# A change to a kernel

A Trainium2 kernel in Tile for eight cores. Each change is traced through the code before it is run; then its result is given, and at the end why.

## The inputs

From the reference program:

~~~python
D_MODEL = 1024
BATCH = 1
SEQ = 256
DEPTH = 1
HEAD_DIM = 64
N_FOX_HEADS = D_MODEL // 128
N_DIFF_HEADS = D_MODEL // 256
DIFF_V_DIM = 2 * HEAD_DIM
FOX_WIDTH = N_FOX_HEADS * HEAD_DIM
DIFF_QK_WIDTH = N_DIFF_HEADS * 2 * HEAD_DIM
DIFF_WIDTH = N_DIFF_HEADS * DIFF_V_DIM
MIX_WIDTH = FOX_WIDTH + DIFF_WIDTH
FOX_Q0 = 0
FOX_K0 = FOX_Q0 + FOX_WIDTH
FOX_V0 = FOX_K0 + FOX_WIDTH
FOX_F0 = FOX_V0 + FOX_WIDTH
DIFF_Q0 = FOX_F0 + N_FOX_HEADS
DIFF_K0 = DIFF_Q0 + DIFF_QK_WIDTH
DIFF_V0 = DIFF_K0 + DIFF_QK_WIDTH
IN_WIDTH = DIFF_V0 + DIFF_WIDTH
BLOCK_Q = 128
NUM_BUCKETS = 32
MAX_DISTANCE = 128
N_EXPERTS = 32
TOP_K = 4
D_FF = D_MODEL
SWIGLU_ALPHA = 1.702
SWIGLU_LIMIT = 7.0
MOE_BLOCK = 256
PLE_DIM = 256
NORM_EPS = 1e-6
NEG_INF = -1e30
kernel_name = 'hybrid_fox_diffattn_moe_ple'
_drawn_inputs = setup_float32
def setup_float32(seed: int = 0) -> dict:
    key = jax.random.key(0)
    ks = jax.random.split(key, 26)
    f32 = jnp.float32
    nrm = lambda k, shape, s: jax.random.normal(k, shape, f32) * s
    gain = lambda k, shape: 1.0 + 0.02 * jax.random.normal(k, shape, f32)
    return {
        'x': nrm(ks[0], (BATCH, SEQ, D_MODEL), 1.0),
        'p': nrm(ks[1], (DEPTH, BATCH, SEQ, PLE_DIM), 1.0),
        'rel_bias': nrm(ks[2], (NUM_BUCKETS, N_DIFF_HEADS), 0.3),
        'g_attn': gain(ks[3], (DEPTH, D_MODEL)),
        'w_in': nrm(ks[4], (DEPTH, D_MODEL, IN_WIDTH), D_MODEL ** -0.5),
        'b_f': 3.0 + 0.5 * jax.random.normal(ks[5], (DEPTH, N_FOX_HEADS), f32),
        'g_fox_q': gain(ks[6], (DEPTH, HEAD_DIM)),
        'g_fox_k': gain(ks[7], (DEPTH, HEAD_DIM)),
        'g_diff_q': gain(ks[8], (DEPTH, HEAD_DIM)),
        'g_diff_k': gain(ks[9], (DEPTH, HEAD_DIM)),
        'lambda_q1': nrm(ks[10], (DEPTH, HEAD_DIM), 0.1),
        'lambda_k1': nrm(ks[11], (DEPTH, HEAD_DIM), 0.1),
        'lambda_q2': nrm(ks[12], (DEPTH, HEAD_DIM), 0.1),
        'lambda_k2': nrm(ks[13], (DEPTH, HEAD_DIM), 0.1),
        'g_subln': gain(ks[14], (DEPTH, DIFF_V_DIM)),
        'w_out': nrm(ks[15], (DEPTH, MIX_WIDTH, D_MODEL), MIX_WIDTH ** -0.5),
        'g_mlp': gain(ks[16], (DEPTH, D_MODEL)),
        'w_router': nrm(ks[17], (DEPTH, D_MODEL, N_EXPERTS), D_MODEL ** -0.5),
        'b_router': nrm(ks[18], (DEPTH, N_EXPERTS), 0.01),
        'w1': nrm(ks[19], (DEPTH, N_EXPERTS, D_MODEL, 2 * D_FF), D_MODEL ** -0.5),
        'b1': nrm(ks[20], (DEPTH, N_EXPERTS, 2 * D_FF), 0.01),
        'w2': nrm(ks[21], (DEPTH, N_EXPERTS, D_FF, D_MODEL), D_FF ** -0.5),
        'b2': nrm(ks[22], (DEPTH, N_EXPERTS, D_MODEL), 0.01),
        'g_ple': gain(ks[23], (DEPTH, D_MODEL)),
        'w_ple_gate': nrm(ks[24], (DEPTH, D_MODEL, D_MODEL), D_MODEL ** -0.5),
        'w_ple_proj': nrm(ks[25], (DEPTH, PLE_DIM, D_MODEL), PLE_DIM ** -0.5),
    }
def setup_float32(seed=0):
    import zlib
    import numpy as np
    out = dict(_drawn_inputs(seed))
    spreads = {}
    factors = {'g_fox_q': 5.014,
     'g_fox_k': 5.149,
     'lambda_q1': 6.816,
     'g_subln': 2.746,
     'b1': 8.0,
     'b2': 8.0,
     'g_ple': 200.0,
     'b_router': 2.892}
    for name, (base, spread) in spreads.items():
        noise = np.random.default_rng([zlib.crc32(name.encode()), seed]).standard_normal(out[name].shape)
        drawn = base * np.exp(spread * noise) if base else spread * noise
        out[name] = __import__('jax').numpy.asarray(drawn.astype(out[name].dtype))
    for name, factor in factors.items():
        out[name] = (out[name] * factor).astype(out[name].dtype)
    return out
def setup_inputs():
    return {k: jnp.asarray(v).astype(jnp.bfloat16) for k, v in setup_float32(0).items()}
~~~

## The kernel

This version passes the check below.

~~~python
import math
import ml_dtypes
import numpy as np
import concourse.bass as bass
from concourse import mybir
BF = mybir.dt.bfloat16
F32 = mybir.dt.float32
I32 = mybir.dt.int32
ACT = mybir.ActivationFunctionType
ALU = mybir.AluOpType
AX = mybir.AxisListType
EX = ("core_a", "core_b", "hbm")
GROUPS = [list(range(8))]
NEG = -1e30
EPS = 1e-6
W_BUFS = 14
ORDER = mybir.DependencyInfo(mybir.DependencyClass.NoSync, mybir.DependencyReason.SCHED_ONLY)
def input_shard_spec():
    return {
        "w_out": (None, None, EX),
        "w_router": (None, EX, None),
        "w1": (None, EX, None, None),
        "b1": (None, EX, None),
        "w2": (None, EX, None, None),
        "b2": (None, EX, None),
    }
def _bucket(n):
    n = max(n, 0)
    if n < 16:
        return n
    nf = np.float32(max(n, 1))
    v = np.log(nf / np.float32(16)).astype(np.float32) / np.float32(math.log(128 / 16)) * np.float32(16)
    return min(16 + int(v), 31)
def _consts():
    i = np.arange(128)
    ident = np.eye(128)
    anti = np.eye(128)[::-1]
    mask = np.where(i[None, :] <= i[:, None], 0.0, NEG)
    su = (i[:, None] < i[None, :]).astype(np.float64)
    ones = np.ones((128, 128))
    iota = np.tile(np.arange(256)[None, :], (128, 1)).astype(np.float64)
    si = np.zeros((128, 2, 32))
    for a in range(2):
        for t in range(16):
            si[t::16, a, a * 16 + t] = 1.0
    blk = (i[:, None] % 32 == i[None, :] % 32).astype(np.float64)
    oh = np.zeros((128, 384))
    for m in range(383):
        n = 255 - m
        if n >= 0:
            oh[_bucket(n), m] = 1.0
        else:
            oh[32, m] = NEG
    pack = np.concatenate([ident, anti, mask, su, ones, iota, si.reshape(128, 64), blk], axis=1)
    own = np.zeros((8, 128, 2, 32))
    for c in range(8):
        for o in range(32):
            own[c, 16 * c + o % 16, o // 16, o] = 1.0
    return pack.astype(ml_dtypes.bfloat16), oh[:33].astype(ml_dtypes.bfloat16), own.reshape(8, 128, 64).astype(ml_dtypes.bfloat16)
def kernel(tc, ins, outs):
    nc = tc.nc
    V, A, T, G, SP = nc.vector, nc.scalar, nc.tensor, nc.gpsimd, nc.sync
    PSUM = bass.MemoryType.PSUM
    out = outs[0]
    x, p_in, w_in = ins["x"][0], ins["p"][0, 0], ins["w_in"][0]
    w_out, w_rt = ins["w_out"][0], ins["w_router"][0]
    w1, b1, w2, b2 = ins["w1"][0], ins["b1"][0], ins["w2"][0], ins["b2"][0]
    pack_np, oh_np, own_np = _consts()
    oh_d = nc.inline_tensor(oh_np, name="coh")
    pack_d = nc.inline_tensor(pack_np, name="cpack")
    own_d = nc.inline_tensor(own_np, name="cown")
    CW = pack_np.shape[1]
    A.preload_act_table_set("natural_log_exp_and_others")
    import contextlib
    st = contextlib.ExitStack()
    with st:
        cst = st.enter_context(tc.sbuf_pool(name="cst", bufs=1))
        wst = st.enter_context(tc.sbuf_pool(name="wst", bufs=W_BUFS))
        dr = st.enter_context(tc.tile_pool(name="dr", bufs=1, space=bass.MemoryType.DRAM))
        st.enter_context(tc.manual_schedule())
        ck = cst.tile([128, CW], BF, name="ck")
        x_sb = cst.tile([128, 2, 1024], BF, name="x_sb")
        PK = [cst.tile([128, 8, 98], F32, name=f"PK{a}") for a in range(2)]
        RS = [cst.tile([128, 1024], BF, name=f"RS{a}") for a in range(2)]
        own = cst.tile([128, 2, 32], BF, name="own")
        identf = cst.tile([128, 128], F32, name="identf")
        blkf = cst.tile([128, 128], F32, name="blkf")
        onesf = cst.tile([128, 128], F32, name="onesf")
        VT = cst.tile([128, 24], F32, name="VT")
        b1g = cst.tile([128, 32], F32, name="b1g")
        b1l = cst.tile([128, 32], F32, name="b1l")
        b2s = cst.tile([4, 1024], BF, name="b2s")
        pp = cst.tile([128, 256], BF, name="pp")
        br_t = cst.tile([128, 32], BF, name="br_t")
        epst = cst.tile([128, 1], F32, name="epst")
        pT = cst.tile([128, 2, 32], BF, name="pT")
        wpj = cst.tile([128, 2, 1024], BF, name="wpj")
        p_sb = cst.tile([32, 256], BF, name="p_sb")
        zer = cst.tile([128, 256], BF, name="zer")
        rt = cst.tile([128, 2], F32, name="rt")
        rt1 = cst.tile([128, 2], F32, name="rt1")
        swi = [[cst.tile([128, 4, 256], BF, name=f"{n}_{b}") for n in "gls"] for b in range(2)]
        ident = ck[:, 0:128]
        anti = ck[:, 128:256]
        maskc = ck[:, 256:384]
        su = ck[:, 384:512]
        ones = ck[:, 512:640]
        iota = ck[:, 640:896]
        si = ck[:, 896:960].rearrange("p (a o) -> p a o", a=2)
        blk = ck[:, 960:1088]
        def rsqrt(dst, src, tmp, scale):
            A.activation(tmp, src, ACT.Ln, bias=epst[:], scale=scale)
            A.activation(dst, tmp, ACT.Exp, scale=-0.5)
        with tc.sbuf_pool(name="at", bufs=1) as at:
            wi = at.tile([128, 8, 577], BF, name="wi")
            MX = [at.tile([128, 8, 2, 128], BF, name=f"MX{a}") for a in range(2)]
            mixT = [at.tile([128, 2, 128], BF, name=f"mixT{a}") for a in range(2)]
            pk = [at.tile([128, 98], F32, name=f"pk{a}") for a in range(2)]
            VA = at.tile([8, 128], BF, name="VA")
            VR = at.tile([8, 128], BF, name="VR")
            VL = at.tile([16, 128], BF, name="VL")
            rel = at.tile([33, 1], BF, name="rel")
            oht = at.tile([33, 384], BF, name="oht")
            oh = oht[:]
            bf_t = at.tile([128, 1], BF, name="bf_t")
            lams = at.tile([1, 4, 64], BF, name="lams")
            wo = at.tile([128, 8, 128], BF, name="wo")
            wr_b = at.tile([128, 32], BF, name="wr_b")
            BR = at.tile([32, 256], BF, name="BR")
            zz = at.tile([128, 512], BF, name="zz")
            UO = at.tile([128, 256], F32, name="UO")
            V.memset(VR[:], 1.25)
            V.memset(zz[:], 0.0)
            V.memset(rel[32:33, :], 1.0)
            V.memset(epst[:], EPS)
            V.memset(onesf[:], 1.0)
            V.memset(UO[:, 128:256], 1.0)
            bd = at.tile([128, 128], BF, name="bd")
            V.memset(bd[:], 0.0)
            for i in range(2):
                V.memset(bd[i * 64:(i + 1) * 64, i * 64:(i + 1) * 64], 1.0)
            for a in range(2):
                V.memset(pk[a][:, 97:98], 0.0)
            A.dma_start(out=ck[:, 0:128], in_=pack_d[:, 0:128])
            A.dma_start(out=VA[:], in_=ins["g_attn"][0].rearrange("(k p) -> k p", p=128))
            A.dma_start(out=oht[:], in_=oh_d[:, :])
            A.dma_start(out=ck[:, 128:], in_=pack_d[:, 128:])
            wsrc = w_in.rearrange("(k p) n -> p k n", p=128)
            for r, nm in enumerate(("g_diff_q", "g_diff_k", "g_fox_q", "g_fox_k")):
                G.dma_start(out=VR[r:r + 1, :].rearrange("o (h d) -> o h d", h=2), in_=ins[nm][:, :].unsqueeze(1).to_broadcast([1, 2, 64]))
            for i, lam_ in enumerate(("lambda_q1", "lambda_k1", "lambda_q2", "lambda_k2")):
                G.dma_start(out=lams[:, i, :], in_=ins[lam_][:, :])
            g_pid = G.partition_id()
            G.dma_start(out=wi[:, :, 576:577], in_=wsrc[:, :, bass.ds(g_pid + 1536, 1)])
            for a in range(2):
                SP.dma_start(out=x_sb[:, a, :], in_=x[a * 128:(a + 1) * 128, :])
            sp_pid = SP.partition_id()
            v_pid = V.partition_id()
            sp_d = sp_pid // 2
            SP.dma_start(out=rel[0:32, :], in_=ins["rel_bias"][:, bass.ds(sp_d, 1)])
            sp_h = sp_pid % 2
            cols = [
                (0, 128, sp_d * 128 + 1544),
                (128, 128, sp_d * 128 + 2056),
                (256, 64, sp_pid * 64),
                (320, 64, sp_pid * 64 + 512),
                (384, 64, sp_pid * 64 + 1024),
                (448, 64, sp_pid * 64 + 2568),
                (512, 64, sp_d * 128 + 2632 - sp_h * 64),
            ]
            def wload(cs):
                for o, wd, off in cs:
                    SP.dma_start(out=wi[:, :, o:o + wd], in_=wsrc[:, :, bass.ds(off, wd)])
            wload(cols[0:2])
            SP.dma_start(out=VR[4:5, 64:128], in_=ins["g_subln"][:, bass.ds(sp_h * 64, 64)])
            SP.dma_start(out=VR[5:6, :], in_=ins["g_mlp"][:, bass.ds(sp_pid * 128, 128)])
            SP.dma_start(out=bf_t[:], in_=ins["b_f"][0, bass.ds(sp_pid, 1)].partition_broadcast(128))
            wload(cols[2:])
            for hf in range(2):
                SP.dma_start(out=wo[hf * 64:(hf + 1) * 64, :, :], in_=w_out[hf * 512:(hf + 1) * 512, :].rearrange("(r i) n -> i r n", i=64))
            stream = []
            w1t, w2t = {}, {}
            def load(t, src):
                for o, i_ in zip(t, src):
                    stream.append(SP.dma_start(out=o, in_=i_))
            for e in range(4):
                s1 = w1[e].rearrange("(k p) n -> p k n", p=128)
                for j in range(4):
                    w1t[e, j] = t = wst.tile([128, 2, 2048], BF, name="wt")
                    hs = [(i, slice(n * 1024, (n + 1) * 1024)) for i in range(2) for n in range(2)]
                    load([t[:, i, n] for i, n in hs], [s1[:, 2 * j + i, n] for i, n in hs])
                if e == 3:
                    load([wpj[:, k, :] for k in range(2)], [ins["w_ple_proj"][0][k * 128:(k + 1) * 128, :] for k in range(2)])
                s2 = w2[e].rearrange("(k p) n -> p k n", p=128)
                for j in range(2):
                    w2t[e, j] = t = wst.tile([128, 4, 1024], BF, name="wt")
                    load([t[:, i, :] for i in range(4)], [s2[:, 4 * j + i, :] for i in range(4)])
            Wg = []
            for j in range(2):
                t = wst.tile([128, 4, 1024], BF, name="wt")
                load([t[:, i, :] for i in range(4)], [ins["w_ple_gate"][0][(4 * j + i) * 128:(4 * j + i + 1) * 128, :] for i in range(4)])
                Wg.append(t)
            for i in range(4, len(stream)):
                tc.add_manual_dep(stream[i].ins, stream[i - 4].ins.name,
                                  mybir.DependencyInfo(mybir.DependencyClass.Sync, mybir.DependencyReason.DATA),
                                  reason="throttle")
            ss = at.tile([128, 2], F32, name="ss")
            lnt = at.tile([128, 2], F32, name="lnt")
            rx = at.tile([128, 2], F32, name="rx")
            erow = at.tile([1, 256], BF, name="erow")
            rbrow = at.tile([1, 384], BF, name="rbrow")
            rb_d = dr.tile([1, 384], BF, name="rb_d")
            H = at.tile([128, 256], BF, name="H")
            xh = at.tile([128, 8, 256], BF, name="xh")
            xl = at.tile([128, 8, 256], BF, name="xl")
            xoc = at.tile([128, 2, 128], BF, name="xoc")
            v_sb = [at.tile([128, 192], BF, name=f"v{a}") for a in range(2)]
            fl = at.tile([128, 2], F32, name="fl")
            ga = at.tile([128, 8], F32, name="ga")
            bff = at.tile([128, 1], F32, name="bff")
            sq = [at.tile([128, 256], BF, name=f"sq{c}") for c in range(3)]
            rr = [at.tile([128, 256], F32, name=f"rr{c}") for c in range(3)]
            lf = at.tile([128, 2], F32, name="lf")
            fa = at.tile([128, 2], F32, name="fa")
            fqT = at.tile([65, 256], F32, name="fqT")
            fkT = at.tile([65, 256], F32, name="fkT")
            dqT = at.tile([128, 256], F32, name="dqT")
            dkT = at.tile([128, 256], F32, name="dkT")
            lamn = at.tile([128, 1], F32, name="lamn")
            gqf = at.tile([128, 1], F32, name="gqf")
            gqd = at.tile([128, 1], F32, name="gqd")
            gm = at.tile([128, 1], F32, name="gm")
            wr_f = at.tile([128, 32], F32, name="wr_f")
            lp = at.tile([1, 2, 64], F32, name="lp")
            ls = at.tile([1, 4], F32, name="ls")
            nm = [at.tile([128, 3], F32, name=f"nm{a}") for a in range(2)]
            sm = [at.tile([128, 3], F32, name=f"sm{a}") for a in range(2)]
            rs = [at.tile([128, 4], F32, name=f"rs{a}") for a in range(2)]
            E = [at.tile([128, 3, 128 * (a + 1)], BF, name=f"E{a}") for a in range(2)]
            eT = [[at.tile([128, a + 1, 128], BF, name=f"eT{a}{i}") for i in range(2)] for a in range(2)]
            mix = [at.tile([128, 128], F32, name=f"mix{a}") for a in range(2)]
            oj = at.tile([128, 128], F32, name="oj")
            so = at.tile([128, 3, 2], F32, name="so")
            with tc.tile_pool(name="ps1", bufs=1, space=PSUM) as ps1, \
                    tc.collective(replica_groups=GROUPS, shared_outs=[MX[0][:], MX[1][:]], sems=2) as cc:
                def bank():
                    return ps1.tile([128, 512], F32, name="bk", bufs=8)
                xt = [bank()[:].bitcast(BF).rearrange("p (k t) -> p k t", k=4) for _ in range(2)]
                tiny = bank()
                PT = [bank() for _ in range(3)]
                pb = [bank() for _ in range(2)]
                def warm(n):
                    for _ in range(n):
                        T.matmul(pb[1][:], zz[:, 0:128], zz[:], start=True, stop=True)
                warm(7)
                gps = tiny[:, 0:4].bitcast(BF)
                T.transpose(gps, VA[:], ident[0:8, 0:8])
                V.tensor_copy(ga[:], gps)
                V.tensor_copy(identf[:], ident)
                for k in range(8):
                    for a in range(2):
                        T.transpose(xt[k % 2][:, k // 2, a * 128:(a + 1) * 128], x_sb[:, a, k * 128:(k + 1) * 128], ident)
                rbp = tiny[0:1, 64:448]
                T.matmul(rbp, rel[:], oh, start=True, stop=True)
                warm(4)
                for k in range(8):
                    if k % 2:
                        V.tensor_scalar(xh[:, k, :], xt[1][:, k // 2, :], ga[:, k:k + 1], None, op0=ALU.mult)
                    else:
                        A.activation(xh[:, k, :], xt[0][:, k // 2, :], ACT.Copy, scale=ga[:, k:k + 1])
                V.tensor_copy(xoc[:], x_sb[:, :, bass.ds(v_pid * 128, 128)])
                V.tensor_copy(rbrow[:], rbp)
                for k in range(8):
                    V.scalar_tensor_tensor(xl[:, k, :], xt[k % 2][:, k // 2, :], ga[:, k:k + 1], xh[:, k, :], op0=ALU.mult, op1=ALU.subtract)
                G.memset(fqT[64:65, :], 1.0)
                G.dma_start(out=rb_d[:], in_=rbrow[:])
                G.dma_start(out=H[:], in_=_hankel(rb_d[:]))
                G.dma_start(out=wr_b[:], in_=w_rt[:, :])
                G.dma_start(out=VL[0:8, :], in_=ins["g_mlp"][0].rearrange("(k p) -> k p", p=128))
                G.dma_start(out=VL[8:16, :], in_=ins["g_ple"][0].rearrange("(k p) -> k p", p=128))
                G.dma_start(out=BR[:], in_=b1.rearrange("e (f n) -> (e f) n", n=256))
                G.dma_start(out=br_t[:], in_=ins["b_router"][0].partition_broadcast(128))
                G.dma_start(out=b2s[:], in_=b2[:, :])
                pv_ = p_in.rearrange("(a s t) d -> s a t d", a=2, s=8)
                for a in range(2):
                    G.dma_start(out=p_sb[a * 16:(a + 1) * 16, :], in_=pv_[bass.ds(g_pid, 1), a].rearrange("s t d -> (s t) d"))
                G.dma_start(out=own[:], in_=own_d[bass.ds(g_pid, 1), :, :].rearrange("o p f -> (o p) f").rearrange("p (a f) -> p a f", a=2))
                for a in range(2):
                    A.activation(x_sb[:, a, :], x_sb[:, a, :], ACT.Square, accum_out=ss[:, a:a + 1])
                G.memset(zer[:], 0.0)
                for b in range(2):
                    for t in swi[b]:
                        G.memset(t[:], 0.0)
                def chunk(c, i):
                    for k in range(8):
                        T.matmul(PT[c][:, 0:256], wi[:, k, c * 128:(c + 1) * 128], (xh, xl)[i][:, k, :], start=k == 0 and i == 0, stop=k == 7 and i == 1)
                def vproj(a):
                    for k in range(8):
                        T.matmul(pb[a][:, 0:192], xh[:, k, a * 128:(a + 1) * 128], wi[:, k, 384:576], start=k == 0, stop=k == 7)
                def fproj(a):
                    for k in range(8):
                        T.matmul(tiny[:, 400 + a:401 + a], xh[:, k, a * 128:(a + 1) * 128], wi[:, k, 576:577], start=k == 0, stop=k == 7)
                def square(c):
                    A.activation(sq[c][:], PT[c][:, 0:256], ACT.Square)
                def norm(c):
                    T.matmul(PT[c][:, 256:512], bd[:], sq[c][:], start=True, stop=False)
                    T.matmul(PT[c][:, 256:512], ones[0:1, :], erow[:], start=False, stop=True)
                    A.activation(rr[c][:], PT[c][:, 256:512], ACT.Ln, scale=1.0 / 64)
                    A.activation(rr[c][:], rr[c][:], ACT.Exp, scale=-0.5)
                chunk(0, 0)
                chunk(1, 0)
                for a in range(2):
                    T.transpose(tiny[0:1, 64 + a * 128:192 + a * 128], ss[:, a:a + 1], identf[:])
                rsqrt(rx[:], ss[:], lnt[:], 1.0 / 1024)
                chunk(0, 1)
                square(0)
                V.tensor_scalar(erow[:], tiny[0:1, 64:320], 64 * EPS / 1024, 64 * EPS * EPS, op0=ALU.mult, op1=ALU.add)
                chunk(1, 1)
                norm(0)
                square(1)
                vps = tiny[:, 8:12].bitcast(BF)
                T.transpose(vps, VR[:], ident[0:8, 0:8])
                V.tensor_copy(VT[:, 16:24], vps)
                V.scalar_tensor_tensor(gqd[:], VT[:, 16:17], 0.125, VT[:, 17:18], op0=ALU.mult, op1=ALU.mult)
                V.scalar_tensor_tensor(gqf[:], VT[:, 18:19], 0.125, VT[:, 19:20], op0=ALU.mult, op1=ALU.mult)
                V.tensor_tensor(lp[:], lams[:, 0::2, :], lams[:, 1::2, :], op=ALU.mult)
                V.tensor_reduce(ls[:, 0:2], lp[:], axis=AX.X, op=ALU.add)
                V.tensor_copy(bff[:], bf_t[:])
                chunk(2, 0)
                norm(1)
                A.activation(ls[:, 2:4], ls[:, 0:2], ACT.Exp)
                V.tensor_tensor(UO[:, 0:128], su, ident, op=ALU.add)
                V.scalar_tensor_tensor(dqT[:], PT[0][:, 0:256], gqd[:], rr[0][:], op0=ALU.mult, op1=ALU.mult)
                V.scalar_tensor_tensor(ls[:, 0:1], ls[:, 3:4], -0.2, ls[:, 2:3], op0=ALU.add, op1=ALU.subtract)
                for a in range(2):
                    fproj(a)
                for a in range(2):
                    V.tensor_scalar(fl[:, a:a + 1], tiny[:, 400 + a:401 + a], rx[:, a:a + 1], bff[:], op0=ALU.mult, op1=ALU.add)
                V.scalar_tensor_tensor(fa[:], fl[:], -1.0, fl[:], op0=ALU.mult, op1=ALU.min)
                A.activation(fa[:], fa[:], ACT.Exp)
                A.activation(fa[:], fa[:], ACT.Ln, bias=1.0)
                V.tensor_tensor(dkT[:], PT[1][:, 0:256], rr[1][:], op=ALU.mult)
                V.scalar_tensor_tensor(lf[:], fl[:], 0.0, fa[:], op0=ALU.min, op1=ALU.subtract)
                chunk(2, 1)
                square(2)
                vproj(0)
                T.matmul(tiny[:, 4:5], onesf[0:1, :], ls[:, 0:1], start=True, stop=True)
                V.tensor_copy(lamn[:], tiny[:, 4:5])
                cps = bank()[0:1, 0:256]
                T.matmul(cps, lf[:, 0:1], UO[:], start=True, stop=False)
                T.matmul(cps[:, 128:256], lf[:, 1:2], UO[:, 0:128], start=False, stop=True)
                SS = [[None] * 3 for _ in range(2)]
                def sdiff(a):
                    ke = 128 * (a + 1)
                    sl = slice(a * 128, (a + 1) * 128)
                    for j in range(2):
                        js = slice(j * 64, (j + 1) * 64)
                        SS[a][j] = s = bank()[:, 0:ke]
                        T.matmul(s, dqT[js, sl], dkT[js, 0:ke], start=True, stop=False)
                        T.matmul(s, anti, H[:, 256 - ke:256], start=False, stop=True)
                def sfox(a):
                    ke = 128 * (a + 1)
                    sl = slice(a * 128, (a + 1) * 128)
                    SS[a][2] = s = bank()[:, 0:ke]
                    T.matmul(s, fqT[:, sl], fkT[:, 0:ke], start=True, stop=False)
                    T.matmul(s[:, sl], ident, maskc, start=False, stop=True)
                def soft(a, i):
                    V.tensor_reduce(nm[a][:, i:i + 1], SS[a][i], axis=AX.X, op=ALU.max, negate=True)
                    A.activation(E[a][:, i, :], SS[a][i], ACT.Exp, bias=nm[a][:, i:i + 1], accum_out=sm[a][:, i:i + 1])
                def comb(a):
                    V.reciprocal(rs[a][:, 0:2], sm[a][:, 0:2])
                    V.scalar_tensor_tensor(rs[a][:, 3:4], rs[a][:, 1:2], lamn[:], sm[a][:, 0:1], op0=ALU.mult, op1=ALU.mult)
                    V.scalar_tensor_tensor(E[a][:, 0, :], E[a][:, 1, :], rs[a][:, 3:4], E[a][:, 0, :], op0=ALU.mult, op1=ALU.add)
                def ptr(a, i):
                    t = bank()[:].bitcast(BF)[:, 0:128 * (a + 1)].rearrange("p (b t) -> p b t", b=a + 1)
                    for b in range(a + 1):
                        T.transpose(t[:, b, :], E[a][:, (2, 0)[i], b * 128:(b + 1) * 128], ident)
                    (V.tensor_copy if i else A.copy)(eT[a][i][:], t)
                op = [None, None]
                def pv(a, i):
                    if op[a] is None:
                        op[a] = bank()
                    cs = (slice(0, 64), slice(64, 192))[i]
                    for b in range(a + 1):
                        T.matmul(op[a][:, cs], eT[a][i][:, b, :], v_sb[b][:, cs], start=b == 0, stop=b == a)
                def subln():
                    for a in range(2):
                        A.activation(oj[:], op[a][:, 64:192], ACT.Square, scale=rs[a][:, 0:1], accum_out=so[:, 0, a:a + 1])
                    rsqrt(so[:, 2, :], so[:, 0, :], so[:, 1, :], 1.0 / 128)
                    for a in range(2):
                        V.tensor_scalar(mix[a][:, 0:64], op[a][:, 0:64], rs[a][:, 2:3], None, op0=ALU.mult)
                    for a in range(2):
                        V.tensor_scalar(mix[a][:, 64:128], op[a][:, 64:128], rs[a][:, 0:1], so[:, 2, a:a + 1], op0=ALU.mult, op1=ALU.mult)
                def send(a):
                    mp = bank()[:, 0:128]
                    T.transpose(mp, mix[a][:], identf[:])
                    A.activation(mixT[a][:, 0, :], mp, ACT.Copy, scale=gm[:])
                    V.scalar_tensor_tensor(mixT[a][:, 1, :], mp, gm[:], mixT[a][:, 0, :], op0=ALU.mult, op1=ALU.subtract)
                    return cc.remote_dma_broadcast_einops(MX[a][:], mixT[a][:], remote_sem=cc.sems[a], repeat="R p a f -> S p R a f")
                norm(2)
                vproj(1)
                for a in range(2):
                    A.activation(v_sb[a][:], pb[a][:, 0:192], ACT.Copy, scale=rx[:, a:a + 1])
                V.tensor_scalar(fkT[64:65, :], cps, -1.0, None, op0=ALU.mult)
                sdiff(0)
                sdiff(1)
                V.scalar_tensor_tensor(fqT[0:64, :], PT[2][0:64, 0:256], gqf[0:64, :], rr[2][0:64, :], op0=ALU.mult, op1=ALU.mult)
                V.tensor_tensor(fkT[0:64, :], PT[2][64:128, 0:256], rr[2][64:128, :], op=ALU.mult)
                soft(0, 0)
                soft(0, 1)
                soft(1, 0)
                soft(1, 1)
                sfox(0)
                sfox(1)
                soft(0, 2)
                comb(0)
                soft(1, 2)
                comb(1)
                ptr(0, 1)
                ptr(1, 1)
                ptr(0, 0)
                ptr(1, 0)
                for a in range(2):
                    V.reciprocal(rs[a][:, 2:3], sm[a][:, 2:3])
                V.tensor_scalar(gm[:], VT[:, 20:21], 0.8, None, op0=ALU.mult)
                pv(0, 1)
                pv(1, 1)
                pv(0, 0)
                pv(1, 0)
                subln()
                inc0 = send(0)
                inc1 = send(1)
                V.tensor_copy(wr_f[:], wr_b[:])
                V.tensor_copy(blkf[:], blk)
                wz = bank()
                for _ in range(8):
                    T.matmul(wz[:], ident, ck[:, 0:512], start=True, stop=True)
                cc.wait_inc(cc.sems[0], inc0, acquire=[MX[0][:]])
                cc.wait_inc(cc.sems[1], inc1, acquire=[MX[1][:]])
            with tc.tile_pool(name="ps3", bufs=1, space=PSUM) as ps3, \
                    tc.collective(replica_groups=GROUPS, shared_outs=[PK[0][:], PK[1][:]], sems=2) as cc:
                hp, htp, lp_ = [[ps3.tile([128, n], F32, name=f"{nm}{a}") for a in range(2)] for nm, n in (("hp", 128), ("htp", 128), ("lp_", 32))]
                ho, hT, hj = [[at.tile([128, 128], F32, name=f"{nm}{a}") for a in range(2)] for nm in ("ho", "hT", "hj")]
                def hproj(a, rr_):
                    for r in rr_:
                        for i in range(2):
                            T.matmul(hp[a][:], MX[a][:, r, i, :], wo[:, r, :], start=r == 0 and i == 0, stop=r == 7 and i == 1)
                def hres(a):
                    V.tensor_tensor(ho[a][:], hp[a][:], xoc[:, a, :], op=ALU.add)
                    A.activation(hj[a][:], ho[a][:], ACT.Square, accum_out=pk[a][:, 96:97])
                    A.activation(pk[a][:, 0:64].bitcast(BF), ho[a][:], ACT.Copy)
                def htrans(a):
                    T.transpose(htp[a][:], ho[a][:], identf[:])
                    V.tensor_scalar(hT[a][:], htp[a][:], VT[:, 21:22], None, op0=ALU.mult)
                def logit(a):
                    T.matmul(lp_[a][:], hT[a][:], wr_f[:], start=True, stop=True)
                    V.tensor_copy(pk[a][:, 64:96], lp_[a][:])
                    return cc.remote_dma_broadcast_einops(PK[a][:], pk[a][:], remote_sem=cc.sems[a], repeat="R p f -> S p R f")
                hproj(0, range(8))
                hres(0)
                hproj(1, range(4))
                htrans(0)
                hproj(1, range(4, 8))
                incs = [logit(0)]
                hres(1)
                htrans(1)
                incs.append(logit(1))
                vls = ps3.tile([128, 16], BF, name="bps", bufs=1)
                T.transpose(vls[:], VL[:], ident[0:16, 0:16])
                V.tensor_copy(VT[:, 0:16], vls[:])
                ptp = ps3.tile([128, 2, 32], BF, name="bps", bufs=1)
                for k in range(2):
                    T.transpose(ptp[:, k, :], p_sb[:, k * 128:(k + 1) * 128], ident[0:32, 0:32])
                V.tensor_copy(pT[:], ptp[:])
                for dst, o in ((b1g, 0), (b1l, 1)):
                    bps = ps3.tile([128, 32], BF, name="bps", bufs=1)
                    T.transpose(bps[:], BR[:, o::2], ident[0:32, 0:32])
                    V.tensor_scalar(dst[:], bps[:], float(o), None, op0=ALU.add)
                wz = ps3.tile([128, 512], F32, name="wz")
                for _ in range(7):
                    T.matmul(wz[:], ident, ck[:, 0:512], start=True, stop=True)
                lg = cst.tile([128, 2, 33], F32, name="lg")
                for a in range(2):
                    cc.wait_inc(cc.sems[a], incs[a], acquire=[PK[a][:]])
                    V.tensor_reduce(lg[:, a, :], PK[a][:, :, 64:97].rearrange("p r e -> p e r"), axis=AX.X, op=ALU.add)
                    for _ in range((2, 4)[a]):
                        T.matmul(wz[:], ident, PK[a][:, 0:4, 0:64].bitcast(BF), start=True, stop=True)
        mo = st.enter_context(tc.sbuf_pool(name="mo", bufs=1))
        xm = mo.tile([128, 2, 8, 128], BF, name="xm")
        Sel = mo.tile([128, 2, 4, 256], BF, name="Sel")
        GST = mo.tile([128, 4, 3, 256], BF, name="GST")
        xgT = mo.tile([128, 8, 4, 256], BF, name="xgT")
        FIN = [xgT[0:32, 4 * h:4 * h + 4].rearrange("p k e n -> p (k e n)").rearrange("p (r g c) -> p r g c", r=8, g=2) for h in range(2)]
        mk = mo.tile([128, 2, 32], BF, name="mk")
        mkl = mo.tile([128, 2, 4], BF, name="mkl")
        gl = mo.tile([128, 2, 4], F32, name="gl")
        glb = mo.tile([128, 2, 4], BF, name="glb")
        gsl = mo.tile([128, 4, 3], F32, name="gsl")
        cn = mo.tile([1, 3], F32, name="cn")
        ci = mo.tile([1, 8], I32, name="ci")
        G.memset(gsl[:], 0.0)
        with tc.tile_pool(name="ps4", bufs=1, space=PSUM) as ps4:
            po = ps4.tile([128, 2, 4], F32, name="po")
            cnp = ps4.tile([1, 4], F32, name="cnp")
            l32, m8, nm1, lr, ex, gs = [[cst.tile([128, n], F32, name=f"{nm}{a}") for a in range(2)] for nm, n in
                                        (("l32", 32), ("m8", 8), ("nm1", 1), ("lr", 32), ("ex", 32), ("gs", 2))]
            pm = mo.tile([128, 2, 4], F32, name="pm")
            rsqrt(rt[:], lg[:, :, 32:33].rearrange("p a o -> p (a o)"), rt1[:], 1.0 / 1024)
            for a in range(2):
                V.scalar_tensor_tensor(l32[a][:], lg[:, a, 0:32], rt[:, a:a + 1], br_t[:], op0=ALU.mult, op1=ALU.add)
            for a in range(2):
                V.max(out=m8[a][:], in_=l32[a][:])
            for a in range(2):
                V.memset(m8[a][:, 4:8], -3.0e38)
            for a in range(2):
                V.match_replace(out=lr[a][:], in_to_replace=m8[a][:], in_values=l32[a][:], imm_value=-3.3e38)
            for a in range(2):
                V.tensor_scalar(mkl[:, a, :], lr[a][:, bass.ds(v_pid * 4, 4)], -3.2e38, None, op0=ALU.is_lt)
            A.activation(xm[:, 0], PK[0][:, :, 0:64].bitcast(BF), ACT.Copy, scale=rt[:, 0:1])
            for a in range(2):
                G.tensor_scalar(nm1[a][:], m8[a][:, 0:1], -1.0, None, op0=ALU.mult)
                A.activation(ex[a][:], l32[a][:], ACT.Exp, bias=nm1[a][:])
            A.preload_act_table_set("sigmoid_and_others")
            T.matmul(cnp[:], ones[:, 0:1], mkl[:, 0, :], start=True, stop=False)
            T.matmul(cnp[:], ones[:, 0:1], mkl[:, 1, :], start=False, stop=True)
            T.matmul(po[:, 0, :], su, mkl[:, 0, :], start=True, stop=True)
            T.matmul(po[:, 1, :], ones, mkl[:, 0, :], start=True, stop=False)
            T.matmul(po[:, 1, :], su, mkl[:, 1, :], start=False, stop=True)
            V.tensor_reduce(cn[:, 0:1], cnp[:], axis=AX.X, op=ALU.max)
            V.tensor_scalar(ci[:, 0:4], cnp[:], 64.0, None, op0=ALU.max)
            V.tensor_scalar(cn[:, 1:2], cn[:, 0:1], -192.0, 512.0, op0=ALU.add, op1=ALU.mult)
            V.tensor_scalar(cn[:, 2:3], cn[:, 0:1], -64.0, 512.0, op0=ALU.add, op1=ALU.mult)
            V.tensor_scalar(ci[:, 4:5], cn[:, 0:1], 64.0, None, op0=ALU.max)
            V.tensor_scalar(ci[:, 5:7], cn[:, 1:3], 64.0, 512.0, op0=ALU.max, op1=ALU.min)
            for a in range(2):
                V.scalar_tensor_tensor(pm[:, a, :], mkl[:, a, :], -1000.0, po[:, a, :], op0=ALU.mult, op1=ALU.add)
            V.tensor_scalar(pm[:], pm[:], 1000.0, None, op0=ALU.add)
            for e in range(4):
                for a in range(2):
                    (V if e < 2 else G).tensor_scalar(Sel[:, a, e, :], iota, pm[:, a, e:e + 1], None, op0=ALU.is_equal)
            V.tensor_scalar(xm[:, 1], PK[1][:, :, 0:64].bitcast(BF), rt[:, 1:2], None, op0=ALU.mult)
            def regs(eng, et):
                _, vs = nc.values_load_multi_w_load_instructions(
                    ci[0:1, 0:7], engines=[et], min_val=1, max_val=512,
                    skip_runtime_bounds_check_because="clamped above: counts lie in 1..256 and widths in 1..512")
                pats = [[(1, vs[e])] for e in range(4)] + [[(1, vs[4]), (256, 2)], [(1, vs[5])], [(1, vs[6])]]
                if eng is not T:
                    pats += [[(1, vs[e]), (256, 4)] for e in range(4)]
                rr = [eng.shape_register(i) for i in range(len(pats))]
                order = [4, 0, 1, 2, 3, 5, 6] + list(range(7, len(pats)))
                for i in range(0, len(order), 4):
                    eng.move_shape([rr[n] for n in order[i:i + 4]], [pats[n] for n in order[i:i + 4]])
                return rr
            wu2 = ps4.tile([128, 512], F32, name="wu2")
            for _ in range(5):
                T.matmul(wu2[:], ident, xm[:, 0, 0:4, :], start=True, stop=True)
            rT = regs(T, mybir.EngineType.PE)
            rV = regs(V, mybir.EngineType.DVE)
            rA = regs(A, mybir.EngineType.Activation)
            def gather(p, tile):
                es = slice(2 * p, 2 * p + 2)
                for k in range(8):
                    gp = tile()[:].rearrange("p (e n) -> p e n", e=2).shape_from_register
                    for a in range(2):
                        T.matmul(gp(rT[4]), xm[:, a, k, :], Sel[:, a, es, :].shape_from_register(rT[4]), start=a == 0, stop=a == 1)
                    if k % 2:
                        V.tensor_scalar(xgT[:, k, es, :].shape_from_register(rV[4]), gp(rV[4]), VT[:, k:k + 1], None, op0=ALU.mult)
                    else:
                        A.activation(xgT[:, k, es, :].shape_from_register(rA[4]), gp(rA[4]), ACT.Copy, scale=VT[:, k:k + 1])
            def gates():
                for a in range(2):
                    V.tensor_scalar(mk[:, a, :], lr[a][:], -3.2e38, None, op0=ALU.is_lt)
                for a in range(2):
                    V.scalar_tensor_tensor(ex[a][:], ex[a][:], 1.0, mk[:, a, :], op0=ALU.mult, op1=ALU.mult, accum_out=gs[a][:, 0:1])
                for a in range(2):
                    V.reciprocal(gs[a][:, 1:2], gs[a][:, 0:1])
                for a in range(2):
                    V.tensor_scalar(gl[:, a, :], ex[a][:, bass.ds(v_pid * 4, 4)], gs[a][:, 1:2], None, op0=ALU.mult)
                V.tensor_copy(glb[:], gl[:])
            gather(0, lambda: ps4.tile([128, 512], F32, name="gp", bufs=4))
        fin = mo.tile([128, 256], BF, name="fin")
        hb = [mo.tile([128, 8, 256], BF, name=f"hb{i}") for i in range(2)]
        oes = [mo.tile([128, 5, 512], BF, name=f"oe{i}") for i in range(2)]
        glT = mo.tile([4, 2, 128], BF, name="glT")
        ysend = [oes[0][:, 2 * a:2 * a + 2, :].rearrange("p c n -> p (c n)") for a in range(2)]
        nh = mo.tile([128, 1], F32, name="nh")
        G.memset(nh[:], -0.5)
        with contextlib.ExitStack() as st2:
            ps5 = st2.enter_context(tc.tile_pool(name="ps5", bufs=1, space=PSUM))
            cc_a2a = contextlib.ExitStack()
            cc = cc_a2a.enter_context(tc.collective(replica_groups=GROUPS, shared_outs=[RS[0][:], RS[1][:]], sems=2))
            y = [[ps5.tile([128, 512], F32, name=f"y{a}{c}") for c in range(2)] for a in range(2)]
            def scratch():
                return ps5.tile([128, 512], F32, name="po2", bufs=2)
            def unit(e, f):
                pg = ps5.tile([128, 512], F32, name="pgl", bufs=2)[:].rearrange("p (o n) -> p o n", o=2)
                for o in range(2):
                    for k in range(8):
                        T.matmul(pg[:, o, :].shape_from_register(rT[e]), w1t[e, k // 2][:, k % 2, 256 * f + o:256 * f + 256:2],
                                 xgT[:, k, e, :].shape_from_register(rT[e]), start=k == 0, stop=k == 7)
                g_, l_, s_ = swi[f // 4]
                i, c = f % 4, e * 8 + f
                if f % 2:
                    for o, d_, b_ in ((0, g_, b1g), (1, l_, b1l)):
                        A.activation(d_[:, i, :].shape_from_register(rA[e]), pg[:, o, :].shape_from_register(rA[e]), ACT.Identity, bias=b_[:, c:c + 1])
                else:
                    for o, d_, b_ in ((0, g_, b1g), (1, l_, b1l)):
                        V.tensor_scalar(d_[:, i, :].shape_from_register(rV[e]), pg[:, o, :].shape_from_register(rV[e]), b_[:, c:c + 1], None, op0=ALU.add)
            def clamp(e, h):
                g_, l_ = [t[:].shape_from_register(rV[7 + e]) for t in swi[h][0:2]]
                V.tensor_scalar(g_, g_, 7.0, None, op0=ALU.min)
                V.tensor_scalar(l_, l_, 8.0, -6.0, op0=ALU.min, op1=ALU.max)
            def sigm(e, h):
                A.activation(swi[h][2][:].shape_from_register(rA[7 + e]), swi[h][0][:].shape_from_register(rA[7 + e]), ACT.Sigmoid, scale=1.702)
            def prod(e, h, step):
                g_, l_, s_ = swi[h]
                for eng, w in ((V, slice(0, 64)), (V if h else G, slice(64, 256))):
                    if step != 1:
                        eng.tensor_tensor(l_[:, :, w], l_[:, :, w], g_[:, :, w], op=ALU.mult)
                    if step != 0:
                        eng.tensor_tensor(hb[e % 2][:, 4 * h:4 * h + 4, w], l_[:, :, w], s_[:, :, w], op=ALU.mult)
            def second(e):
                oe, hbT = oes[e % 2], hb[e % 2]
                ps_ = [scratch()] + [ps5.tile([128, 512], F32, name="pgl", bufs=2) for _ in range(2)] + [scratch() for _ in range(2)]
                def late(f, w, r, o, cs=(0, 1)):
                    for c in cs:
                        T.matmul(ps_[2 * w - 1 + c][:].shape_from_register(rT[r]), hbT[:, f, o:o + 128],
                                 w2t[e, f // 4][:, f % 4, c * 512:(c + 1) * 512].shape_from_register(rT[r]), start=f == 0, stop=f == 7)
                for f in range(8):
                    for c in range(2):
                        T.matmul(ps_[0][c * 64:(c + 1) * 64, :], hbT[:, f, 0:64], w2t[e, f // 4][:, f % 4, c * 512:(c + 1) * 512],
                                 start=f == 0, stop=f == 7, tile_position=(0, c * 64))
                A.activation(oe[:, 0, :], ps_[0][:], ACT.Copy, scale=gsl[:, e, 0:1])
                for w, r, o in ((1, 6, 64), (2, 5, 128)):
                    for c in range(2):
                        for f in range(8):
                            late(f, w, r, o, (c,))
                for w, r in ((1, 6), (2, 5)):
                    for c in range(2):
                        i = 2 * w - 1 + c
                        V.tensor_scalar(oe[:, i, :].shape_from_register(rV[r]), ps_[i][:].shape_from_register(rV[r]), gsl[:, e, w:w + 1], None, op0=ALU.mult)
            def scatter(e):
                oe = oes[e % 2]
                tas = [slice(a * 128, (a + 1) * 128) for a in range(2)]
                def one(a):
                    for c in range(2):
                        h = slice(c * 64, (c + 1) * 64)
                        T.matmul(y[a][c][:], GST[h, e, 0, tas[a]], oe[h, 0, :], start=e == 0, stop=e == 3)
                def rest(a):
                    for w, r in ((1, 6), (2, 5)):
                        for c in range(2):
                            T.matmul(y[a][c][:].shape_from_register(rT[r]), GST[:, e, w, tas[a]], oe[:, 2 * w - 1 + c, :].shape_from_register(rT[r]), start=False, stop=False)
                for step in (rest, one) if e == 3 else (one, rest):
                    for a in range(2):
                        step(a)
            def setup(e):
                t = scratch()
                gt = t[:].bitcast(BF)[:, 0:768].rearrange("p (w t) -> p w t", w=3)
                gq = t[:, 400:403]
                for a in range(2):
                    ta = slice(a * 128, (a + 1) * 128)
                    for c in range(2):
                        T.transpose(gt[c * 64:(c + 1) * 64, 0, ta], Sel[:, a, e, 0:64], ident, **({"tile_position": (0, 64)} if c else {}))
                    for w, o in ((1, 64), (2, 128)):
                        T.transpose(gt[:, w, ta], Sel[:, a, e, o:o + 128], ident)
                for c in range(2):
                    for a in range(2):
                        T.matmul(gq[c * 64:(c + 1) * 64, 0:1], Sel[:, a, e, 0:64], glb[:, a, e:e + 1], start=a == 0, stop=a == 1, tile_position=(0, c * 64))
                for w, o in ((1, 64), (2, 128)):
                    for a in range(2):
                        T.matmul(gq[:, w:w + 1], Sel[:, a, e, o:o + 128], glb[:, a, e:e + 1], start=a == 0, stop=a == 1)
                A.copy(GST[:, e], gt)
                V.tensor_copy(gsl[:, e, 0:2], gq[:, 0:2])
                V.tensor_copy(gsl[64:128, e, 2:3], gq[64:128, 2:3])
            for e in range(4):
                for f in range(8):
                    unit(e, f)
                    if f == 0 and e == 0:
                        gates()
                    if f == 1 and e:
                        scatter(e - 1)
                        if e == 2:
                            for a in range(2):
                                for c in range(2):
                                    T.matmul(y[a][c][:], glT[:, a, :], b2s[:, c * 512:(c + 1) * 512], start=False, stop=False)
                    if f == 4:
                        clamp(e, 0)
                        prod(e, 0, 0)
                    if f == 5:
                        sigm(e, 0)
                    if f == 6:
                        prod(e, 0, 1)
                clamp(e, 1)
                sigm(e, 1)
                prod(e, 1, 2)
                setup(e)
                if e == 0:
                    nb = []
                    def alt():
                        nb.append(0)
                        return scratch() if len(nb) % 2 else ps5.tile([128, 512], F32, name="pgl", bufs=2)
                    gather(1, alt)
                    glp = scratch()[0:4, 0:256].rearrange("p (a t) -> p a t", a=2)
                    for a in range(2):
                        T.transpose(glp[:, a, :], gl[:, a, :], identf[:])
                    V.tensor_copy(glT[:], glp)
                second(e)
            scatter(3)
            incs = []
            for a in range(2):
                V.tensor_copy(ysend[a][:, 0:512], y[a][0][:])
                A.copy(ysend[a][:, 512:1024], y[a][1][:])
                incs.append(cc.remote_dma_broadcast_einops(RS[a][:], ysend[a], remote_sem=cc.sems[a], rearrange="R (S t) d -> S (R t) d"))
            ppp = scratch()[:, 0:256]
            for g in range(4):
                for k in range(2):
                    T.matmul(ppp[g * 32:(g + 1) * 32, :], pT[:, k, :], wpj[:, k, g * 256:(g + 1) * 256], start=k == 0, stop=k == 1, tile_position=(0, g * 32))
            V.tensor_copy(pp[:], ppp)
            h2T = [scratch()[:, 0:128].rearrange("p (i t) -> p i t", i=4) for _ in range(2)]
            h2p, zp = [ps5.tile([128, 512], F32, name="pgl", bufs=2) for _ in range(2)]
            h2p = h2p[:, 0:256]
            def warm(n):
                for _ in range(n):
                    T.matmul(zp[:], ident, xm[:, 0, 0:4, :], start=True, stop=True)
            warm(3)
            def tsum(a, lhs, rhs, last):
                for j in range(8):
                    T.matmul(h2T[j // 4][:, j % 4, :], lhs(j), rhs, start=False, stop=last and j % 4 == 3)
            def rsum(a, lhs, rhs, last):
                for g in range(4):
                    T.matmul(h2p[g * 32:(g + 1) * 32, :], lhs, rhs(g), start=False, stop=last, tile_position=(0, g * 32))
            def hrow(a, j, n):
                return PK[a][:, j:j + n, 0:64].bitcast(BF)
            for t in h2T + [h2p]:
                w = 128 if t is not h2p else 256
                T.matmul(t, zer[:, 0:128], zer[:, 0:w], start=True, stop=False)
            for a in range(2):
                tsum(a, lambda j: hrow(a, j, 1), own[:, a, :], False)
                rsum(a, own[:, a, :], lambda g: hrow(a, 2 * g, 2), False)
            warm(4)
            for a in range(2):
                cc.wait_inc(cc.sems[a], incs[a], acquire=[RS[a][:]])
                tsum(a, lambda j: RS[a][:, j * 128:(j + 1) * 128], si[:, a, :], a == 1)
                rsum(a, si[:, a, :], lambda g: RS[a][:, g * 256:(g + 1) * 256], a == 1)
            cc_a2a.close()
            cc = st2.enter_context(tc.collective(replica_groups=GROUPS, shared_outs=FIN, sems=2))
            hnT = mo.tile([128, 8, 32], BF, name="hnT")
            sj = mo.tile([128, 256], F32, name="sj")
            s2 = mo.tile([128, 3], F32, name="s2")
            zs = mo.tile([128, 256], BF, name="zs")
            zp = zp[:, 0:256]
            def gate(k):
                for g in range(4):
                    T.matmul(zp[g * 32:(g + 1) * 32, :], hnT[:, k, :], Wg[k // 4][:, k % 4, g * 256:(g + 1) * 256], start=k == 0, stop=k == 7, tile_position=(0, g * 32))
            for c in range(2):
                V.tensor_tensor(hnT[:, 4 * c:4 * c + 4, :], h2T[c], VT[:, 8 + 4 * c:12 + 4 * c].unsqueeze(2).to_broadcast([128, 4, 32]), op=ALU.mult)
            A.activation(sj[:], h2p, ACT.Square, accum_out=s2[:, 0:1])
            ssp = y[0][0][:, 0:1]
            for k in range(8):
                gate(k)
                if k == 1:
                    T.matmul(ssp, blkf[:], s2[:, 0:1], start=True, stop=True)
            V.tensor_scalar(s2[:, 1:2], ssp, 1.0 / 1024, EPS, op0=ALU.mult, op1=ALU.add)
            G.tensor_tensor(s2[:, 2:3], s2[:, 1:2], nh[:], op=ALU.pow)
            A.activation(zs[:], zp, ACT.Sigmoid, scale=s2[:, 2:3])
            V.tensor_tensor(zs[:], zs[:], pp[:], op=ALU.mult)
            V.tensor_tensor(fin[:], h2p, zs[:], op=ALU.add)
            incs = [cc.remote_dma_broadcast_einops(FIN[h], fin[64 * h:64 * h + 64, :], remote_sem=cc.sems[h], repeat="R (g o) c -> S o R g c", sizes={"g": 2, "o": 32}) for h in range(2)]
            for h in range(2):
                cc.wait_inc(cc.sems[h], incs[h], acquire=[FIN[h]])
        ov = out[0].rearrange("(a r t) d -> a t r d", a=2, r=8)
        for h in range(2):
            for a, eng in enumerate((SP, A)):
                eng.dma_start(out=ov[a][:, :, h * 512:(h + 1) * 512], in_=FIN[h][a * 16:(a + 1) * 16].rearrange("p r g c -> p r (g c)"))
def _hankel(src):
    return bass.AP(src.tensor, src.offset, [[1, 128], [1, 256]])
~~~

## The check

Each version is built for the chip and then run in the instruction-level simulator with its race detector on. The run must end, and the outputs must be finite and agree with the reference within bounds. A version can fail by a data race, a semaphore race, a deadlock, NaN or inf, wrong values, a read of memory that it has not written, or a refusal by the build. The simulator fills memory that was never written with NaN and refuses most reads of bytes that still belong to an earlier tile. Tile gives a tile its slot at its first write; tiles of one tag take their slots in the order in which the code first writes them, while other ready work may be reordered; a deadlock over slots is found when the kernel is built.

## Change 1, to the kernel above

~~~diff
--- before.py
+++ after.py
@@ -177,7 +177,7 @@
             SP.dma_start(out=bf_t[:], in_=ins["b_f"][0, bass.ds(sp_pid, 1)].partition_broadcast(128))
             wload(cols[2:])
             for hf in range(2):
-                SP.dma_start(out=wo[hf * 64:(hf + 1) * 64, :, :], in_=w_out[hf * 512:(hf + 1) * 512, :].rearrange("(r i) n -> i r n", i=64))
+                SP.dma_start(out=wo[hf * 64:(hf + 1) * 64, :, :].rearrange("p r n -> p (r n)"), in_=w_out[hf * 512:(hf + 1) * 512, :].rearrange("(R q r) n -> q R (r n)", q=8, r=8))
             stream = []
             w1t, w2t = {}, {}
             def load(t, src):
@@ -201,7 +201,7 @@
                 load([t[:, i, :] for i in range(4)], [ins["w_ple_gate"][0][(4 * j + i) * 128:(4 * j + i + 1) * 128, :] for i in range(4)])
                 Wg.append(t)
             for i in range(4, len(stream)):
-                tc.add_manual_dep(stream[i].ins, stream[i - 4].ins.name,
+                tc.add_manual_dep(stream[i].ins, stream[i - (3 if i >= len(stream) - 6 else 4)].ins.name,
                                   mybir.DependencyInfo(mybir.DependencyClass.Sync, mybir.DependencyReason.DATA),
                                   reason="throttle")
             ss = at.tile([128, 2], F32, name="ss")
@@ -396,7 +396,7 @@
                     T.transpose(mp, mix[a][:], identf[:])
                     A.activation(mixT[a][:, 0, :], mp, ACT.Copy, scale=gm[:])
                     V.scalar_tensor_tensor(mixT[a][:, 1, :], mp, gm[:], mixT[a][:, 0, :], op0=ALU.mult, op1=ALU.subtract)
-                    return cc.remote_dma_broadcast_einops(MX[a][:], mixT[a][:], remote_sem=cc.sems[a], repeat="R p a f -> S p R a f")
+                    return cc.remote_dma_broadcast_einops(MX[a][:], mixT[a][:], remote_sem=cc.sems[a], repeat="R (m r) a f -> S (m R) r a f", sizes={"m": 16, "r": 8})
                 norm(2)
                 vproj(1)
                 for a in range(2):
@@ -645,14 +645,19 @@
                 def one(a):
                     for c in range(2):
                         h = slice(c * 64, (c + 1) * 64)
-                        T.matmul(y[a][c][:], GST[h, e, 0, tas[a]], oe[h, 0, :], start=e == 0, stop=e == 3)
+                        T.matmul(y[a][c][:], GST[h, e, 0, tas[a]], oe[h, 0, :], start=e == 0, stop=False)
                 def rest(a):
                     for w, r in ((1, 6), (2, 5)):
                         for c in range(2):
-                            T.matmul(y[a][c][:].shape_from_register(rT[r]), GST[:, e, w, tas[a]], oe[:, 2 * w - 1 + c, :].shape_from_register(rT[r]), start=False, stop=False)
-                for step in (rest, one) if e == 3 else (one, rest):
-                    for a in range(2):
-                        step(a)
+                            T.matmul(y[a][c][:].shape_from_register(rT[r]), GST[:, e, w, tas[a]], oe[:, 2 * w - 1 + c, :].shape_from_register(rT[r]), start=False, stop=e == 3 and w == 2)
+                if e == 3:
+                    for a in range(2):
+                        one(a)
+                        rest(a)
+                else:
+                    for step in (one, rest):
+                        for a in range(2):
+                            step(a)
             def setup(e):
                 t = scratch()
                 gt = t[:].bitcast(BF)[:, 0:768].rearrange("p (w t) -> p w t", w=3)
~~~

### Trace

1. The diff, hunk by hunk.
- Hunk 1: the two SP loads of `wo`. Destination is viewed as [64, 1024], source as `(R q r) n -> q R (r n)`, that is [8, 8, 1024].
- Hunk 2: the throttle edge of the last six stream DMAs goes to `stream[i - 3]` instead of `stream[i - 4]`.
- Hunk 3: the layout in which `mixT[a]` lands in `MX[a]`; semaphores `cc.sems[a]`.
- Hunk 4: `stop` flags in `scatter`, and for e == 3 the order one(0), rest(0), one(1), rest(1) on the four `y` banks.

2. Hunk 1, indices. `w_out` on one core is [1024, 128], since its last axis is sharded (8 · 128 = 1024). With hf = 0, the half has 512 rows and R = 512 / 64 = 8. Source element (q, R, r, n) is row 64R + 8q + r. Read in order q, R, it fills destination partition 8q + R, so `wo[64hf + 8q + R, r, n] = w_out[512hf + 64R + 8q + r, n]`.
- First: q=0, R=0 gives partition 0, rows 0..7.
- Middle: q=3, R=5 gives partition 29, rows 344..351.
- Last, hf=1: q=7, R=7 gives partition 127, rows 1016..1023.
All 128 partitions and all 8 slots are written.

3. Is the mismatch of [64, 1024] against [8, 8, 1024] legal? Both hold 65,536 elements. The merge `(r n)` is legal on the source, because r steps 128 and n counts 128. The merge on the destination is contiguous inside a partition. The pair (q, R) cannot merge on the source (steps 1024 and 8192), so the sides keep different ranks. The Trainium skill's DMA page picks k from each side's slowest dim: largest k ≤ 16 dividing 64 and 8, so 8 engines, which is a speed matter. The same page warns against an SBUF pattern whose later dim steps partitions; here the SBUF side is dim 0 with 64 partitions and one run of 1024, so that trap is avoided. The DRAM side is the one with the extra dim. Whether the builder compares shapes rather than element counts is not in the printed lines, so this stays a residual risk of refusal, not a finding. The descriptor count is far below 65,535.

4. Hunk 3, indices. The source is `R (m r) a f` with m=16, r=8: partition 8m + r of core R. The destination `S (m R) r a f` is partition 8m + R, slot r, and `MX[a]` is [128, 8, 2, 128], so 16 · 8 = 128, r = 8, a = 2, f = 128 fit. Thus `MX[8m+R, r]` holds feature 8m + r of core R.
- m=0, R=0, r=0: partition 0, fox feature 0 of head 0, row 0. `wo[0, 0]` is row 0.
- m=3, R=5, r=2: partition 29, fox feature 26 of core 5, row 320 + 26 = 346. `wo[29, 2]` is 344 + 2 = 346.
- m=15, R=7, r=7: partition 127, feature 127, that is diff feature 63 of core 7, row 512 + 448 + 63 = 1023. `wo[127, 7]` is 1016 + 7 = 1023.
Core R's diff features sit at 512 + 64R, as the old `(r i)` split placed them. Does the reader follow? `T.matmul(hp[a][:], MX[a][:, r, i, :], wo[:, r, :], ...)` contracts 128 partitions and sums over r = 0..7 and both halves i, so the set of 1024 products is unchanged, only regrouped in fp32.

5. Is every byte of `MX[a]` written, and once? Core R writes partitions R, 8+R, ..., 120+R, each over r, a, f, which is 2048 elements, the whole row. Eight cores cover 128 partitions without overlap. `gm` is applied before the send on source partitions, so it keeps its feature order. The wait is on `inc0` or `inc1` as returned by the call, and `acquire=[MX[0][:]]` is unchanged, so no constant goes stale. As in step 3, dim 0 of the destination steps eight partitions and r runs along the row; on the source, 128 rows in order are exactly m then r. How the helper lowers a dim `(m R)` with R inside is not printed.

6. Hunk 2. The stream has 4 · (16 + 8) + 2 + 8 = 106 entries. For i = 100 the edge is to 97, for i = 103 to 100, for i = 105 to 102; i = 99 still goes to 95. Every edge points backwards on the same SP queue, so no cycle. Nothing now throttles on 96. Does that lose data safety? Entry 96 writes part of `w2t[3, 1]`, whose reader `late` or the `ps_[0]` matmul waits for it through Tile's own dependency, not through the throttle. Could a later DMA's increments stand in for 96's? Tile generates those semaphores and the initial SP loads before the stream are already unthrottled; the assignment is not printed, so nothing follows against it. The slots: tile number 25 reuses that of tile 11, `w2t[1, 1]`, whose readers do not depend on the last loads.

7. Hunk 4, values. For e = 0, `one` writes all 512 columns with start=True, then `rest` adds. For e = 1, 2 nothing but `stop` is as before, and `b2s` still adds at e = 2. For e = 3, `one(0)` adds with start=False, then `rest(0)`; each of the six contributions per `y[a]` occurs once. No start is reissued, so no written bit is cleared midway.

8. Does the missing full-width stop matter? `rest` with w=2 uses `rT[5]`, width min(max((cn−192)·512, 64), 512). With a largest count at most 192 it covers 64 of 512 columns, so columns 64..511 never meet stop=True. The Trainium skill's PSUM page states that `last_mm` has no observable effect and that a synchronised read of a partial sum is allowed. The data are complete: the skipped columns were filled by full-width `one` calls. The short width also skips nothing needed, as before; the width rule did not change. This suspicion closes for values; a checker that tracks open groups per element would also object to `cps`, whose stop covers only columns 128..255.

9. Row tiles in one bank. `one(0)` sends rows 0–63 to `y[0][0]` and rows 64–127 to `y[0][1]`, then `rest(0)` uses all 128 rows on `y[0][0]`. The skill's collision concerns different row tiles of one tiling mode in one bank × quadrant. The two half-row matmuls go to two banks, and the following full-height one occupies the rows of both; matmuls complete in program order by the TensorE page.

10. Readers of `y`. `V.tensor_copy(ysend[a][:, 0:512], y[a][0][:])` now may begin after `rest(0)` while TensorE works on `y[1][*]`. Each `y` tile is 512 fp32, one bank, so the banks differ. `ysend` lies in `oes[0]`; e = 3 reads `oes[1]`, and the e = 2 scatter was issued earlier on TensorE, with its reads tracked on `oes[0]`.

11. Weighing. No fault was reached. The riskiest new access is the pair of permuted layouts, and it closes because `wo[8m+R, r]` and `MX[8m+R, r]` name the same feature in every trial of step 4. What remains is a possible refusal over the unequal DMA shapes or the `(m R)` pattern, then an objection to the partial stop. The forecast is a pass.

Verdict before the run: it passes the check (chance of passing: 77 in 100).

### Result

The version passed the check.

## Why change 1 passed

A near version read memory that it had not written, or went out of bounds:

~~~text
concourse.bass_interp.WorkerFailure: Worker process crashed during simulation: 1 (exit code 1), 2 (exit code 1), 3 (exit code 1), 4 (exit code 1), 5 (exit code 1), 6 (exit code 1), 7 (exit code 1), 8 (exit code 1)
Worker 1 raised ValueError: wo_151: access pattern [[16384, 8], [1, 8192]] at element offset 0, with 2-byte elements, spans bytes [0, 16384) of each partition, counted from the tensor's first byte there, but the tensor's bytes there are [0, 2048). On trn2 a run past the end does not wrap into the next partition: it lands on whatever is allocated after the tensor in the same one. Keep the access inside the tensor, or allocate one tensor that covers the whole range
[cut]
~~~

From that version to this one:

~~~diff
--- before.py
+++ after.py
@@ -178,5 +178,5 @@
             wload(cols[2:])
             for hf in range(2):
-                SP.dma_start(out=wo[:].rearrange("(R h q) r n -> h R q (r n)", h=2, q=8)[hf], in_=w_out[hf * 512:(hf + 1) * 512, :].rearrange("(R q r) n -> R q (r n)", q=8, r=8))
+                SP.dma_start(out=wo[hf * 64:(hf + 1) * 64, :, :].rearrange("p r n -> p (r n)"), in_=w_out[hf * 512:(hf + 1) * 512, :].rearrange("(R q r) n -> q R (r n)", q=8, r=8))
             stream = []
             w1t, w2t = {}, {}
@@ -397,5 +397,5 @@
                     A.activation(mixT[a][:, 0, :], mp, ACT.Copy, scale=gm[:])
                     V.scalar_tensor_tensor(mixT[a][:, 1, :], mp, gm[:], mixT[a][:, 0, :], op0=ALU.mult, op1=ALU.subtract)
-                    return cc.remote_dma_broadcast_einops(MX[a][:], mixT[a][:], remote_sem=cc.sems[a], repeat="R (m r) a f -> S (R m) r a f", sizes={"m": 16, "r": 8})
+                    return cc.remote_dma_broadcast_einops(MX[a][:], mixT[a][:], remote_sem=cc.sems[a], repeat="R (m r) a f -> S (m R) r a f", sizes={"m": 16, "r": 8})
                 norm(2)
                 vproj(1)
~~~

The change could most easily have broken in the `wo` load, whose row order must match the order in which `MX[a]` arrives.

The passing line views the destination as `wo[hf * 64:(hf + 1) * 64, :, :].rearrange("p r n -> p (r n)")`. Dim 0 is 64 adjacent partitions, followed by one run of 1,024 two-byte elements: 2,048 bytes, exactly the tile's row. The 8 × 8 blocking stays on the DRAM source.

The near version blocked the SBUF side instead, with `"(R h q) r n -> h R q (r n)"`. Its R stepped 16 partitions, and q, a partition step, became part of one run. The message prints `[[16384, 8], [1, 8192]]`: 16,384 bytes per partition, where the tensor has 2,048. The SBUF and DMA pages state that only dim 0 moves across partitions; the message states that a run past the row's end does not wrap.

The values hold because both sides use one layout. `wo[64hf + 8q + R, r]` holds row 512hf + 64R + 8q + r, and `S (m R) r a f` with m = 8hf + q puts the same feature of core R there. The near version's `(R m)` matched its own `wo` order, so the message points to the view, not to the pairing.

The move of `stop=True` onto a narrower matmul changes no sum, since the PSUM page gives `last_mm` no observable effect.

The trace in hindsight. The forecast was right. Steps 2, 3 and 4 decided it: 64 partitions as dim 0 with one run of 1024, and matching features in `wo` and `MX`.

Step 4 is false in "the set of 1024 products is unchanged": with both halves i, each output element sums 128 × 8 × 2 = 2,048 products, over 1,024 features.

Step 7 is false in "For e = 1, 2 nothing but `stop` is as before": there `stop` stays False in both functions and the order stays one, rest, so nothing changed at all.

The run settles for builder and simulator the doubts on unequal DMA ranks (step 3), the `(m R)` lowering (step 5) and the partial stop (step 8). Steps 3, 5 and 6 left unprinted builder behaviour open. A chip was not run.

To carry over. When a DMA into SBUF is re-blocked to permute rows, check that only dim 0 steps partitions and that each later run stays within the tile's row in bytes; then check that the tensor contracted with it received the same permutation.
